# A change to a kernel

A Trainium2 kernel in Tile. Each change is traced through the code before it is run; then its result is given, and at the end why.

## The inputs

From the reference program:

~~~python
D_MODEL = 1024
BATCH = 1
SEQ = 256
DEPTH = 2
NORM_EPS = 1e-6
D_FF = 2816
CONV_CH = 1024
CONV_WIDTH = 31
SSM_D_INNER = 1024
SSM_HEAD_DIM = 64
SSM_HEADS = SSM_D_INNER // SSM_HEAD_DIM
SSM_GROUPS = 2
SSM_STATE = 128
SSM_CONV_WIDTH = 4
SSM_CHUNK = 128
SSM_XBC = SSM_D_INNER + 2 * SSM_GROUPS * SSM_STATE
HYB_IN_COLS = 2 * CONV_CH + SSM_D_INNER + SSM_XBC + SSM_HEADS
HYB_MIX_WIDTH = CONV_CH + SSM_D_INNER
ATTN_HEAD_DIM = 64
ATTN_HEADS = 8
DILATED_PATTERNS = ((128, 1), (512, 4), (2048, 16))
ATTN_GROUPS = len(DILATED_PATTERNS)
ATTN_BLOCK = 128
ATTN_QKV_COLS = 3 * ATTN_GROUPS * ATTN_HEADS * ATTN_HEAD_DIM
ATTN_OUT_WIDTH = ATTN_HEADS * ATTN_HEAD_DIM
N_EVEN = (DEPTH + 1) // 2
N_ODD = DEPTH // 2
kernel_name = 'hybrid_conv_ssd_dilated_attn_macaron'
_drawn_inputs = setup_inputs
def setup_inputs(seed: int = 0) -> dict:
    key = jax.random.key(seed)
    ks = jax.random.split(key, 20)
    def normal(k, shape, scale):
        return jax.random.normal(k, shape, jnp.float32) * scale
    x = normal(ks[0], (BATCH, SEQ, D_MODEL), 1.0)
    norm_g = 1.0 + normal(ks[1], (DEPTH, 6, D_MODEL), 0.05)
    ffn_w1 = normal(ks[2], (DEPTH, 2, D_MODEL, 2 * D_FF), D_MODEL ** -0.5)
    ffn_w2 = normal(ks[3], (DEPTH, 2, D_FF, D_MODEL), D_FF ** -0.5)
    hyb_w_in = normal(ks[4], (N_EVEN, D_MODEL, HYB_IN_COLS), D_MODEL ** -0.5)
    conv_dw_w = normal(ks[5], (N_EVEN, CONV_WIDTH, CONV_CH), CONV_WIDTH ** -0.5)
    conv_dw_b = normal(ks[6], (N_EVEN, CONV_CH), 0.02)
    conv_ln_g = 1.0 + normal(ks[7], (N_EVEN, CONV_CH), 0.05)
    conv_ln_b = normal(ks[8], (N_EVEN, CONV_CH), 0.02)
    ssm_conv_w = normal(ks[9], (N_EVEN, SSM_CONV_WIDTH, SSM_XBC), SSM_CONV_WIDTH ** -0.5)
    ssm_conv_b = normal(ks[10], (N_EVEN, SSM_XBC), 0.02)
    dt0 = jnp.exp(jax.random.uniform(ks[11], (N_EVEN, SSM_HEADS), jnp.float32, math.log(1e-3), math.log(1e-1)))
    ssm_dt_bias = dt0 + jnp.log(-jnp.expm1(-dt0))
    ssm_a_log = jnp.log(jax.random.uniform(ks[12], (N_EVEN, SSM_HEADS), jnp.float32, 1.0, 16.0))
    ssm_d = 1.0 + normal(ks[13], (N_EVEN, SSM_HEADS), 0.1)
    ssm_norm_g = 1.0 + normal(ks[14], (N_EVEN, SSM_D_INNER), 0.05)
    hyb_w_out = normal(ks[15], (N_EVEN, HYB_MIX_WIDTH, D_MODEL), HYB_MIX_WIDTH ** -0.5)
    attn_w_qkv = normal(ks[16], (N_ODD, D_MODEL, ATTN_QKV_COLS), D_MODEL ** -0.5)
    attn_w_o = normal(ks[17], (N_ODD, ATTN_OUT_WIDTH, D_MODEL), ATTN_OUT_WIDTH ** -0.5)
    return {'x': x, 'norm_g': norm_g, 'ffn_w1': ffn_w1, 'ffn_w2': ffn_w2, 'hyb_w_in': hyb_w_in, 'conv_dw_w': conv_dw_w, 'conv_dw_b': conv_dw_b, 'conv_ln_g': conv_ln_g, 'conv_ln_b': conv_ln_b, 'ssm_conv_w': ssm_conv_w, 'ssm_conv_b': ssm_conv_b, 'ssm_dt_bias': ssm_dt_bias, 'ssm_a_log': ssm_a_log, 'ssm_d': ssm_d, 'ssm_norm_g': ssm_norm_g, 'hyb_w_out': hyb_w_out, 'attn_w_qkv': attn_w_qkv, 'attn_w_o': attn_w_o}
def setup_inputs(seed=0):
    import zlib
    import numpy as np
    out = dict(_drawn_inputs(seed))
    spreads = {}
    factors = {'conv_ln_b': 5.765, 'ssm_conv_b': 2.676}
    for name, (base, spread) in spreads.items():
        noise = np.random.default_rng([zlib.crc32(name.encode()), seed]).standard_normal(out[name].shape)
        drawn = base * np.exp(spread * noise) if base else spread * noise
        out[name] = jnp.asarray(drawn.astype(out[name].dtype))
    for name, factor in factors.items():
        out[name] = (out[name] * factor).astype(out[name].dtype)
    return out
~~~

## The kernel

This version passes the check below. Parts that the changes do not touch are left out, as marked.

~~~python
from contextlib import ExitStack, contextmanager
import numpy as np
import concourse.bass as bass
import concourse.tile as tile
from concourse import mybir
from concourse._compat import with_exitstack
F32 = mybir.dt.float32
F32R = mybir.dt.float32r
BF16 = mybir.dt.bfloat16
AF = mybir.ActivationFunctionType
ALU = mybir.AluOpType
AX = mybir.AxisListType
PSUM = bass.MemoryType.PSUM
P = 128
D = 1024
DFF = 2816
SEQ = 256
NT = SEQ // P
KB = D // P
EPS = 1e-6
NCHUNK = DFF // 256
NEG = -1e30
DILATIONS = ((128, 1), (512, 4), (2048, 16))
RAW_BUFS = 2
W_BUFS = 6
AHEAD = 4
HURRY = 2000
LATE = 800
PIECE = 1024
FFN_BUFS = {"h": 8, "pr": 2, "pt": 4, "sg": 3, "a": 4, "w": 2, "t": 2}
HYB_BUFS = {"s": 14, "cv": 5, "pt": 4, "sg": 2, "a": 4, "w": 2, "t": 1, "c": 1}
ATT_BUFS = {"v": 4, "qk": 5, "s": 6, "pT": 3, "num": 2, "a": 4, "w": 2, "t": 2}
def _unit_a(cols512):
    a = cols512.reshape(KB, P, 512).transpose(1, 0, 2)
    return [a[:, 0:4].reshape(P, 2048), a[:, 4:8].reshape(P, 2048)]
def _unit_b(cols256):
    return [cols256.reshape(KB, P, 256).transpose(1, 0, 2).reshape(P, 2048)]
def _unit_k(rows256):
    return [rows256.reshape(2, P, D).transpose(1, 0, 2).reshape(P, 2048)]
def _ffn_units(w1, w2):
    def g(c):
        return w1[:, c * 256 : (c + 1) * 256]
    def u(c):
        return w1[:, DFF + c * 256 : DFF + (c + 1) * 256]
    def o(c):
        return _unit_k(w2[c * 256 : (c + 1) * 256])
# ... lines 47 to 59 left out
    def val(j):
        return w_in[:, j * 256 : (j + 1) * 256]
    def gate(j):
        return w_in[:, D + j * 256 : D + (j + 1) * 256]
# ... lines 64 to 77 left out
    def sec(s, g):
        a = s * 1536 + g * 512
        return w_qkv[:, a : a + 512]
# ... lines 81 to 91 left out
def _weight_units(i):
    w1, w2 = i["ffn_w1"], i["ffn_w2"]
    out = _ffn_units(w1[0, 0], w2[0, 0])
    out += _hyb_units(i["hyb_w_in"][0], i["hyb_w_out"][0])
    out += _ffn_units(w1[0, 1], w2[0, 1])
    out += _ffn_units(w1[1, 0], w2[1, 0])
    out += _attn_units(i["attn_w_qkv"][0], i["attn_w_o"][0])
    out += _ffn_units(w1[1, 1], w2[1, 1])
    return out
def _chan(a):
    k, c = a.shape
    return a.reshape(k, c // P, P).transpose(2, 1, 0).reshape(P, -1)
# ... lines 104 to 106 left out
    after = (p[:, None] > p[None, :]) * 1.0
    upto = (p[:, None] <= p[None, :]) * 1.0
    tabs = []
# ... lines 110 to 116 left out
C_ID, C_AFTER, C_UPTO, C_TAB = 0, P, 2 * P, 3 * P
N_TAB = 3 * 3 * P
N_CONST = C_TAB + N_TAB
H_DW, H_DB, H_LG, H_LB, H_SW, H_SB = 0, 248, 256, 264, 272, 320
N_CHAN = 332
class Kernel:
    def __init__(self, ctx, tc, x, weights, w_dt, gains, chan, heads, dt_bias, consts, out):
# ... lines 124 to 128 left out
        self.use_unit = 0
        self.units = {}
        self.bg = []
        pool = lambda name, bufs, **kw: ctx.enter_context(tc.tile_pool(name=name, bufs=bufs, **kw))
        self.raw = pool("raw", RAW_BUFS)
        self.wts = pool("wts", W_BUFS)
        self.across = pool("across", 8)
        self.gpool = pool("gpool", 2)
        self.small = pool("small", 12)
        self.keep = pool("keep", 1)
        nc = self.nc
        self.h = [self.keep.tile([P, D], F32, name=f"h{t}", tag=f"h{t}") for t in range(NT)]
        for t in range(NT):
            nc.sync.dma_start(out=self.h[t], in_=x[t * P : (t + 1) * P, :])
        cst = self.keep.tile([P, C_TAB], F32, name="cst", tag="cst")
        nc.sync.dma_start(out=cst, in_=consts[:, 0:C_TAB])
        self.cst, self.consts = cst, consts
        self.ident = cst[:, C_ID : C_ID + P]
        self.mhalf = self.keep.tile([P, 1], F32, name="mhalf", tag="mhalf")
        nc.gpsimd.memset(self.mhalf, -0.5)
        self.chan = self.keep.tile([P, N_CHAN], F32, name="chan", tag="chan")
        self.heads = self.keep.tile([P, 2, 16], F32, name="heads", tag="heads")
        self.dt_bias = self.keep.tile([16, 1], F32, name="dtb", tag="dtb")
        self.in_small = (chan, heads, dt_bias, w_dt)
    def nm(self, s):
        self.n += 1
        return f"{s}_{self.n}"
    def slot(self, shape, dt=F32, tag="s"):
        return self.phase_sb.tile(shape, dt, name=self.nm(tag), tag=tag, bufs=self.bufs[tag])
    @contextmanager
    def phase(self, name, bufs):
        self.bufs = bufs
        with self.tc.tile_pool(name=self.nm(name), bufs=1, reuse_waits="tile") as sb:
            with self.tc.tile_pool(name=self.nm(name), bufs=1, space=PSUM, reuse_waits="tile") as ps:
                self.phase_sb, self.phase_ps = sb, ps
                yield
    def sm(self, cols, tag=""):
        return self.small.tile([P, cols], F32, name=self.nm("m"), tag=f"m{cols}{tag}", bufs=4 if tag else 12)
    def ps(self, shape, tag="w"):
        return self.phase_ps.tile(shape, F32, name=self.nm("p" + tag), tag=tag, bufs=self.bufs[tag])
    def across_tile(self, tag, dt=F32, shape=(P, 512)):
        return self.across.tile(list(shape), dt, name=self.nm(tag), tag=tag, bufs=8 if tag == "x" else 2)
    def acc_tile(self):
        return [self.ps([P, 512], "a") for _ in range(2)]
    def gain(self, i):
        g = self.gpool.tile([P, D], F32, name=self.nm("g"), tag="g")
        self.nc.sync.dma_start(out=g, in_=self.gains[i : i + 1, :].partition_broadcast(P).rearrange("p a d -> p (a d)"))
        return g
    def split(self, hi, lo, src):
        self.nc.scalar.activation(hi, src, AF.Copy)
        self.nc.vector.tensor_tensor(out=lo, in0=src, in1=hi.bitcast(F32), op=ALU.subtract)
    def prefetch(self, upto):
        while self.next_unit < min(upto, self.weights.shape[0]):
            i = self.next_unit
            raw = self.raw.tile([P, 2048], F32, name=self.nm("raw"), tag="raw")
            self.nc.sync.dma_start(out=raw, in_=self.weights[i])
            hi = self.wts.tile([P, 2048], F32R, name=self.nm("wh"), tag="wh")
            lo = self.wts.tile([P, 2048], F32R, name=self.nm("wl"), tag="wl")
            with self.tc.high_priority(offset=-LATE):
                for c in range(0, 2048, PIECE):
                    self.split(hi[:, c : c + PIECE], lo[:, c : c + PIECE], raw[:, c : c + PIECE])
            self.units[i] = (hi, lo)
            self.next_unit += 1
    def unit(self, inner):
        i = self.use_unit
        self.use_unit += 1
        self.prefetch(i + 1 + AHEAD)
        hi, lo = self.units.pop(i)
        r = lambda a: a.rearrange("p (k n) -> p k n", n=inner)
        return r(hi), r(lo)
    def mm3(self, out, a, b, start, stop):
        mm = self.nc.tensor.matmul
        mm(out, a[0], b[0], start=start, stop=False)
        mm(out, a[0], b[1], start=False, stop=False)
        mm(out, a[1], b[0], start=False, stop=stop)
    def transposed_tile(self):
        pair = lambda: [self.across_tile("x", F32R, [P, NT, 2, P]) for _ in range(KB // 2)]
        return pair(), pair()
    def xa(self, xT, t, kb):
        return tuple(part[kb // 2][:, t, kb % 2, :] for part in xT)
    def xb(self, xT, kb):
        return tuple(part[kb // 2][:, :, kb % 2, :] for part in xT)
    def tok_major(self, ps_half, xT, t, units):
        for kb in range(KB):
            hi, lo = units[kb // 4]
            k = kb % 4
            self.mm3(ps_half, self.xa(xT, t, kb), (hi[:, k, :], lo[:, k, :]), kb == 0, kb == KB - 1)
    def feat_major(self, ps, xT, unit, blk):
        o = ps.rearrange("p (t n) -> p t n", t=NT)
        hi, lo = unit
        for kb in range(KB):
            w = tuple(a[:, kb, blk * P : (blk + 1) * P] for a in (hi, lo))
            x = self.xb(xT, kb)
            mm = self.nc.tensor.matmul
            mm(o, w[0], x[0], start=kb == 0, stop=False)
            mm(o, w[0], x[1], start=False, stop=False)
            mm(o, w[1], x[0], start=False, stop=kb == KB - 1)
    def acc_pairs(self, acc, lhs, unit, kk, start, stop):
        hi, lo = unit
        for hf in range(2):
            c = slice(hf * 512, (hf + 1) * 512)
            self.mm3(acc[hf], lhs, (hi[:, kk, c], lo[:, kk, c]), start, stop)
    def to_transposed(self, src, hi_of, lo_of, n):
        nc = self.nc
        for q in range(n // 4):
            ps = self.ps([P, 4, P], "t")
            for k in range(4):
                nc.tensor.transpose(ps[:, k, :], src[q][:, k * P : (k + 1) * P], self.ident)
            for j in range(2):
                nc.scalar.activation(hi_of(2 * q + j), ps[:, 2 * j : 2 * j + 2, :], AF.Copy)
            for j in range(2):
                nc.vector.tensor_tensor(out=lo_of(2 * q + j), in0=ps[:, 2 * j : 2 * j + 2, :], in1=hi_of(2 * q + j).bitcast(F32), op=ALU.subtract)
    def rstd(self, sums, eps, tag=""):
        nc = self.nc
        v = self.sm(1, tag)
        nc.vector.tensor_scalar(v, sums[:, 0:1], sums[:, 1:2], eps, ALU.add, ALU.add)
        r = self.sm(1, tag)
        nc.gpsimd.tensor_tensor(out=r, in0=v, in1=self.mhalf, op=ALU.pow)
        return r
    def sumsq(self, acc, src, scale):
        junk = self.gpool.tile([P, 512], BF16, name=self.nm("j"), tag="junk")
        self.nc.scalar.activation(junk, src, AF.Square, scale=scale, accum_out=acc)
    def post_pre(self, t, y, half, gpost, gpre, xT, last=False):
        with self.tc.high_priority(offset=HURRY):
            self._post_pre(t, y, half, gpost, gpre, xT, last)
    def _post_pre(self, t, y, half, gpost, gpre, xT, last):
        nc = self.nc
        f = 2.0 if half else 1.0
        h = self.h[t]
        hs = [slice(hf * 512, (hf + 1) * 512) for hf in range(2)]
        yg = [self.across_tile(f"y{t}") for _ in range(2)]
        if y is not None:
            ss = self.sm(2, t)
            for hf in range(2):
                self.sumsq(ss[:, hf : hf + 1], y[hf], f / 32.0)
                if hf == 1:
                    r = self.rstd(ss, f * f * EPS, t)
                nc.vector.tensor_tensor(out=yg[hf], in0=y[hf], in1=gpost[:, hs[hf]], op=ALU.mult)
        s2 = self.sm(2, t) if gpre is not None else None
        for hf in range(2):
            if y is not None:
                nc.vector.scalar_tensor_tensor(out=h[:, hs[hf]], in0=yg[hf], scalar=r, in1=h[:, hs[hf]], op0=ALU.mult, op1=ALU.add)
            if last:
                nc.sync.dma_start(out=self.out[t * P : (t + 1) * P, hs[hf]], in_=h[:, hs[hf]])
# ... lines 273 to 280 left out
        self.to_transposed(yg, lambda j: xT[0][j][:, t], lambda j: xT[1][j][:, t], KB)
    def gated_tok(self, xT, func, consume):
        nc = self.nc
        units = [[self.unit(512), self.unit(512)] for _ in range(2)]
        prods = []
        for t in range(NT):
            row = []
            for c in range(2):
                ps = self.ps([P, 512])
                self.tok_major(ps, xT, t, units[c])
                row.append(self.gate_mul(ps, func))
            prods.append(row)
        for c in range(2):
            pt = self.ps([P, NT, 2, P], "t")
            for t in range(NT):
                for b in range(2):
                    nc.tensor.transpose(pt[:, t, b, :], prods[t][c][:, b * P : (b + 1) * P], self.ident)
            consume(c, pt.rearrange("p t b n -> p b t n"))
    def gate_mul(self, ps, func, out=None):
        if out is None:
            out = self.slot([P, 256], tag="pt")
        sg = self.slot([P, 256], tag="sg")
        self.nc.scalar.activation(sg, ps[:, 0:256], func)
        self.nc.vector.tensor_tensor(out=out, in0=sg, in1=ps[:, 256:512], op=ALU.mult)
        return out
    def gated_feat(self, xT, func, tag):
        first, second = self.unit(256), self.unit(256)
        out = self.slot([P, 2, SEQ], tag=tag)
        for b in range(2):
            ps = self.ps([P, 512])
            self.feat_major(ps[:, 0:256], xT, first, b)
            self.feat_major(ps[:, 256:512], xT, second, b)
            self.gate_mul(ps, func, out[:, b, :])
        return out
    def ffn(self, xT, done):
        nc = self.nc
        hid = {}
        def hid_tile(c):
            hid[c] = tuple(self.slot([P, NT, 2, P], F32R, "h") for _ in range(2))
            return tuple(a.rearrange("p t b n -> p b t n") for a in hid[c])
        def consume(c, src):
            hi, lo = hid_tile(c)
            nc.scalar.activation(hi, src, AF.Copy)
            nc.vector.tensor_tensor(out=lo, in0=src, in1=hi.bitcast(F32), op=ALU.subtract)
        self.gated_tok(xT, AF.Silu, consume)
        acc = [None, None]
        def down(c, t, unit):
            if acc[t] is None:
                acc[t] = self.acc_tile()
            for b in range(2):
                self.acc_pairs(acc[t], (hid[c][0][:, t, b, :], hid[c][1][:, t, b, :]), unit, b, c == 0 and b == 0, c == NCHUNK - 1 and b == 1)
        for c in range(2, NCHUNK):
            pr = self.gated_feat(xT, AF.Silu, "pr")
            hi, lo = hid_tile(c)
            self.split(hi, lo, pr.rearrange("p b (t n) -> p b t n", t=NT))
            ready = [0, 1] if c == 2 else [c - 1] if c <= NCHUNK - 3 else []
            for d in ready:
                unit = self.unit(D)
                for t in range(NT):
# ... lines 340 to 345 left out
    def hybrid(self, xT, done):
        nc = self.nc
        chan = self.chan
        src_chan, src_heads, src_dtb, src_wdt = self.in_small
        glu = []
        def consume(c, src):
            g = self.slot([P, 2, SEQ], tag="cv")
            nc.scalar.activation(g.rearrange("p b (t n) -> p b t n", t=NT), src, AF.Copy)
            glu.append(g)
        self.gated_tok(xT, AF.Sigmoid, consume)
        for c in (2, 3):
            glu.append(self.gated_feat(xT, AF.Sigmoid, "cv"))
        def long_conv():
            out = []
            for j in range(4):
                acc = self.ps([P, 2, SEQ], "c")
                for b in range(2):
                    ct = 2 * j + b
                    w = chan[:, H_DW + ct * 31 : H_DW + ct * 31 + 31]
                    nc.scalar.activation(acc[:, b, :], glu[j][:, b, :], AF.Identity, bias=chan[:, H_DB + ct : H_DB + ct + 1], scale=w[:, 30:31])
                for s in range(1, 31):
                    for b in range(2):
                        w = chan[:, H_DW + (2 * j + b) * 31 + 30 - s :][:, 0:1]
                        nc.vector.scalar_tensor_tensor(out=acc[:, b, s:], in0=glu[j][:, b, : SEQ - s], scalar=w, in1=acc[:, b, s:], op0=ALU.mult, op1=ALU.add)
                o = self.slot([P, 2, SEQ], tag="cv")
                nc.scalar.activation(o, acc, AF.Copy)
                out += [o[:, 0, :], o[:, 1, :]]
            return out
# ... lines 374 to 389 left out
        pd, pt = self.ps([P, SEQ]), self.ps([P, NT * 16])
# ... lines 391 to 401 left out
        N = NT * 16
        xr = self.sm(N)
        nc.vector.tensor_copy(out=xr, in_=pt)
        V = nc.vector
# ... lines 406 to 421 left out
        after = self.cst[:, C_AFTER : C_AFTER + P]
        upto = self.cst[:, C_UPTO : C_UPTO + P]
        cb = self.slot([P, NT, 2, P])
        for t in range(NT):
            pc = self.ps([P, 2, P])
            for g in range(2):
                nc.tensor.matmul(pc[:, g, :], bT[:, g, t * P : (t + 1) * P], cT[:, g, t * P : (t + 1) * P], start=True, stop=True)
            V.tensor_tensor(out=cb[:, t], in0=pc, in1=upto.unsqueeze(1).to_broadcast([P, 2, P]), op=ALU.mult)
        pb, pg = self.ps([P, 2, P]), self.ps([P, 16])
        for g in range(2):
            nc.tensor.transpose(pb[:, g, :], bT[:, g, 0:P], self.ident)
        nc.tensor.matmul(pg, upto, a[:, 16:32], start=True, stop=True)
        b0 = self.slot([P, 2, P])
        V.tensor_copy(out=b0, in_=pb)
        grow = self.sm(16)
        nc.scalar.activation(grow, pg, AF.Exp, scale=-1.0)
        scale0 = self.sm(16)
        def decays(t, g):
            out = []
            for k in (2 * g, 2 * g + 1):
                am = self.slot([P, 4, P])
                nc.gpsimd.tensor_tensor(
                    out=am,
# ... lines 445 to 458 left out
            return out
        xs = [[None, None] for _ in range(NT)]
        for half in range(2):
            px = [self.ps([P, 512], "a") for _ in range(NT)]
            for j in (2 * half, 2 * half + 1):
                xc = xbc_pair(j)
                for b in range(2):
                    for t in range(NT):
                        c = (j % 2) * 2 + b
                        nc.tensor.transpose(px[t][:, c * P : (c + 1) * P], xc[:, b, t * P : (t + 1) * P], self.ident)
            for t in range(NT):
                xs[t][half] = self.slot([P, 512])
                nc.scalar.activation(xs[t][half], px[t], AF.Copy)
        def by_head(vec, n=8):
            return vec.unsqueeze(2).to_broadcast([P, n, 64])
        def heads_view(ap):
            return ap.rearrange("p (h c) -> p h c", c=64)
        zu = [[self.unit(512), self.unit(512)] for _ in range(2)]
        zs = []
        for t in range(NT):
            row = []
            for c in range(2):
                ps = self.ps([P, 512])
                self.tok_major(ps, xT, t, zu[c])
                z = self.across_tile(f"y{t}")
                nc.scalar.activation(z, ps, AF.Silu)
                row.append(z)
            zs.append(row)
        gy = self.gain(12)
        ybT = [[self.across_tile("x", F32R, [P, NT, 2, P]) for _ in range(4)] for _ in range(2)]
        st = [None, None]
        for t in range(NT):
            ss = self.sm(2)
            for g in range(2):
                hs = slice(8 * g, 8 * g + 8)
                lt = decays(t, g)
                y = xs[t][g]
                py = self.ps([P, 512], "a")
                for hh in range(8):
                    nc.tensor.matmul(py[:, hh * 64 : (hh + 1) * 64], lt[hh // 4][:, hh % 4, :], y[:, hh * 64 : (hh + 1) * 64], start=True, stop=True)
                if t == 0:
                    xk = self.slot([P, 512])
# ... lines 501 to 507 left out
                if t == 1:
                    po = self.ps([P, 512])
                    nc.tensor.matmul(po, cT[:, g, P : 2 * P], st[g], start=True, stop=True)
                    yo = self.slot([P, 512])
                    V.tensor_tensor(out=heads_view(yo), in0=heads_view(po), in1=by_head(grow[:, hs]), op=ALU.mult)
                    V.tensor_tensor(out=y, in0=y, in1=yo, op=ALU.add)
                V.tensor_tensor(out=y, in0=y, in1=zs[t][g], op=ALU.mult)
                self.sumsq(ss[:, g : g + 1], y, 1 / 32.0)
            r = self.rstd(ss, EPS)
            for g in range(2):
                V.scalar_tensor_tensor(out=xs[t][g], in0=xs[t][g], scalar=r, in1=gy[:, g * 512 : (g + 1) * 512], op0=ALU.mult, op1=ALU.mult)
            self.to_transposed(xs[t], lambda j: ybT[0][j][:, t], lambda j: ybT[1][j][:, t], KB)
        acc = [None] * NT
        def out_unit(src, j, t, unit, start, stop):
            for b in range(2):
                self.acc_pairs(acc[t], self.xa(src, t, 2 * j + b), unit, b, start and b == 0, stop and b == 1)
        for t in range(NT):
            acc[t] = self.acc_tile()
        for j in range(4):
            unit = self.unit(D)
            for t in range(NT):
                out_unit(ybT, j, t, unit, j == 0, False)
        hid = long_conv()
        cn = []
        for t in range(NT):
            s1 = self.sm(2)
            c = [self.slot([P, 512]) for _ in range(2)]
            for g in range(2):
                pl = self.ps([P, 512])
                for b in range(4):
                    nc.tensor.transpose(pl[:, b * P : (b + 1) * P], hid[4 * g + b][:, t * P : (t + 1) * P], self.ident)
                nc.scalar.activation(c[g], pl, AF.Identity, accum_out=s1[:, g : g + 1])
            nm = self.sm(1)
            V.tensor_scalar(nm, s1[:, 0:1], s1[:, 1:2], -1.0 / D, ALU.add, ALU.mult)
            s2 = self.sm(2)
            for g in range(2):
                V.tensor_scalar(c[g], c[g], nm, None, ALU.add)
                self.sumsq(s2[:, g : g + 1], c[g], 1 / 32.0)
            r = self.rstd(s2, EPS)
            for g in range(2):
                V.tensor_scalar(c[g], c[g], r, None, ALU.mult)
            cn.append(c)
        yaT = [[self.slot([P, NT, 2, P], F32R) for _ in range(4)] for _ in range(2)]
        for t in range(NT):
            for q in range(2):
                pl = self.ps([P, 4, P], "t")
                for k in range(4):
                    nc.tensor.transpose(pl[:, k, :], cn[t][q][:, k * P : (k + 1) * P], self.ident)
                for j in range(2):
                    sl = self.slot([P, 2, P])
                    for b in range(2):
                        k = 4 * q + 2 * j + b
                        nc.scalar.activation(sl[:, b, :], pl[:, 2 * j + b, :], AF.Silu, bias=chan[:, H_LB + k : H_LB + k + 1], scale=chan[:, H_LG + k : H_LG + k + 1])
                    self.split(yaT[0][2 * q + j][:, t], yaT[1][2 * q + j][:, t], sl)
        unit = self.unit(D)
        for t in range(NT):
            out_unit(yaT, 0, t, unit, False, False)
        tail = [(j, self.unit(D)) for j in (1, 2, 3)]
        for t in range(NT):
# ... lines 567 to 569 left out
    def load_small(self):
        nc = self.nc
        chan, heads, dtb, wdt = self.in_small
        nc.sync.dma_start(out=self.chan, in_=chan)
        nc.sync.dma_start(out=self.heads, in_=heads.partition_broadcast(P))
        nc.sync.dma_start(out=self.dt_bias, in_=dtb)
        raw = self.keep.tile([P, KB, 16], F32, name="wdt", tag="wdt")
        nc.sync.dma_start(out=raw, in_=wdt)
        self.wdt = tuple(self.keep.tile([P, KB, 16], F32R, name=n, tag=n) for n in ("wdth", "wdtl"))
        self.split(self.wdt[0], self.wdt[1], raw)
    def attention(self, xT, done):
        nc = self.nc
        V = nc.vector
        vs = [None] * 3
        tabs = self.phase_sb.tile([P, N_TAB], F32, name="tabs", tag="tabs", bufs=1)
        nc.sync.dma_start(out=tabs, in_=self.consts[:, C_TAB:])
        def values(groups):
            units = [[self.unit(512), self.unit(512)] for _ in groups]
            for t in range(NT):
                for i, g in enumerate(groups):
                    ps = self.ps([P, 512])
                    self.tok_major(ps, xT, t, units[i])
                    v = self.slot([P, 512], tag="v")
                    nc.scalar.activation(v, ps, AF.Copy)
                    vs[g] = (vs[g] or []) + [v]
        def proj(scale):
            tiles = []
            for _ in range(2):
                unit = self.unit(256)
                o = self.slot([P, 2, SEQ], tag="qk")
                for b in range(2):
                    ps = self.ps([P, SEQ])
                    self.feat_major(ps, xT, unit, b)
                    nc.scalar.activation(o[:, b, :], ps, AF.Copy, scale=scale)
                tiles.append(o)
            return tiles
        top = [None] * NT
        den = [None] * NT
        num = [None] * NT
        def softmax(g, qT, kT):
            probs = []
            for t in range(NT):
                nk = (t + 1) * P
                per = 4 // (t + 1)
                tab0 = g * 3 * P + (P if t else 0)
                tab = tabs[:, tab0 : tab0 + nk]
                mx = self.sm(8)
                tiles = {}
                mxv = mx.rearrange("p (b r) -> p b r", r=2)
                for i in range(4 // per):
                    ps = [self.ps([P, per, nk], "a") for _ in range(2)]
                    for j in range(per):
                        b = i * per + j
                        for r in range(2):
                            rows = slice(r * 64, r * 64 + 64)
                            q = qT[b // 2][rows, b % 2, t * P : (t + 1) * P]
                            k = kT[b // 2][rows, b % 2, 0:nk]
                            nc.tensor.matmul(ps[r][:, j, :], q, k, start=True, stop=True)
                    for r in range(2):
                        s = self.slot([P, per, nk])
                        for j in range(per):
                            hd = 2 * (i * per + j) + r
                            V.scalar_tensor_tensor(out=s[:, j, :], in0=tab, scalar=2.0 ** -(hd + 1), in1=ps[r][:, j, :], op0=ALU.mult, op1=ALU.add)
                            tiles[hd] = s[:, j, :]
                        V.tensor_reduce(out=mxv[:, i * per : (i + 1) * per, r], in_=s, axis=AX.X, op=ALU.max)
                if top[t] is not None:
                    V.tensor_tensor(out=mx, in0=mx, in1=top[t], op=ALU.max)
                nmx = self.sm(8)
                V.tensor_scalar(nmx, mx, -1.0, None, ALU.mult)
                old = None
                if top[t] is not None:
                    old = self.sm(8)
                    V.tensor_tensor(out=old, in0=top[t], in1=mx, op=ALU.subtract)
                    nc.scalar.activation(old, old, AF.Exp)
                sums = self.sm(8)
                for hd in range(8):
                    s = tiles[hd]
                    nc.scalar.activation(s, s, AF.Exp, bias=nmx[:, hd : hd + 1], accum_out=sums[:, hd : hd + 1])
                if old is not None:
                    nd = self.sm(8)
                    V.tensor_tensor(out=nd, in0=den[t], in1=old, op=ALU.mult)
                    V.tensor_tensor(out=nd, in0=nd, in1=sums, op=ALU.add)
                    den[t] = nd
                else:
                    den[t] = sums
                top[t] = mx
                probs.append((tiles, old))
            return probs
        def weigh(g, probs):
            for t in range(NT):
                tiles, old = probs[t]
                nb = t + 1
                pT = []
                for i in range(2 * nb):
                    ps = self.ps([P, 4, P], "t")
                    for j in range(4):
                        idx = i * 4 + j
                        hd, kb = idx // nb, idx % nb
                        nc.tensor.transpose(ps[:, j, :], tiles[hd][:, kb * P : (kb + 1) * P], self.ident)
                    s = self.slot([P, 4, P], tag="pT")
                    nc.scalar.activation(s, ps, AF.Copy)
                    pT.append(s)
                po = self.ps([P, 512], "a")
                for hd in range(8):
                    for kb in range(nb):
                        idx = hd * nb + kb
                        nc.tensor.matmul(po[:, hd * 64 : (hd + 1) * 64], pT[idx // 4][:, idx % 4, :], vs[g][kb][:, hd * 64 : (hd + 1) * 64], start=kb == 0, stop=kb == nb - 1)
                if num[t] is None:
                    num[t] = self.slot([P, 512], tag="num")
                    nc.scalar.activation(num[t], po, AF.Copy)
                else:
                    hv = num[t].rearrange("p (h c) -> p h c", c=64)
                    V.tensor_tensor(out=hv, in0=hv, in1=old.unsqueeze(2).to_broadcast([P, 8, 64]), op=ALU.mult)
                    V.tensor_tensor(out=num[t], in0=num[t], in1=po, op=ALU.add)
        values([0, 1])
        p = []
        for g in range(3):
            qT = proj(0.125)
            kT = proj(1.0)
            p.append(softmax(g, qT, kT))
            if g:
                weigh(g - 1, p[g - 1])
        values([2])
        weigh(2, p[2])
        oT = [[self.across_tile("x", F32R, [P, NT, 2, P]) for _ in range(2)] for _ in range(2)]
        for t in range(NT):
            r = self.sm(8)
            V.reciprocal(out=r, in_=den[t])
            hv = num[t].rearrange("p (h c) -> p h c", c=64)
            V.tensor_tensor(out=hv, in0=hv, in1=r.unsqueeze(2).to_broadcast([P, 8, 64]), op=ALU.mult)
            self.to_transposed([num[t]], lambda j: oT[0][j][:, t], lambda j: oT[1][j][:, t], 4)
        units = [self.unit(D) for _ in range(2)]
        for t in range(NT):
            acc = self.acc_tile()
            for j in range(2):
                for b in range(2):
                    self.acc_pairs(acc, self.xa(oT, t, 2 * j + b), units[j], b, j == 0 and b == 0, j == 1 and b == 1)
            done(t, acc)
    def run(self):
        stages = [
            (self.ffn, FFN_BUFS),
            (self.hybrid, HYB_BUFS),
            (self.ffn, FFN_BUFS),
            (self.ffn, FFN_BUFS),
            (self.attention, ATT_BUFS),
            (self.ffn, FFN_BUFS),
        ]
        xT = None
        for i, (stage, bufs) in enumerate(stages):
            half = stage == self.ffn
            with self.phase(stage.__name__, bufs):
                if xT is None:
                    xT = self.transposed_tile()
                    g = self.gain(0)
                    self.prefetch(2)
                    for t in range(NT):
                        self.post_pre(t, None, False, None, g, xT)
                    self.load_small()
                box = {}
                def done(t, y):
                    last = i == len(stages) - 1
                    if t == 0:
                        box["post"] = self.gain(2 * i + 1)
                        box["pre"] = None if last else self.gain(2 * i + 2)
                        box["x"] = None if last else self.transposed_tile()
                    self.post_pre(t, y, half, box["post"], box["pre"], box["x"], last=last)
                stage(xT, done)
                xT = box["x"]
@with_exitstack
def tile_hybrid_blocks(ctx: ExitStack, tc: tile.TileContext, *args):
    Kernel(ctx, tc, *args).run()
def kernel(**inputs):
    import concourse.bacc as bacc
    from concourse.bass_utils import run_bass_kernel_spmd
    i = {k: np.asarray(v) for k, v in inputs.items()}
    units = np.stack(_weight_units(i))
    arrays = {
        "x": i["x"].reshape(SEQ, D),
        "weights": units,
        "w_dt": i["hyb_w_in"][0][:, 4608:].reshape(KB, P, 16).transpose(1, 0, 2),
# ... lines 750 to 767 left out
    for name, a in arrays.items():
        feed[f"in_{name}"] = np.ascontiguousarray(a)
        args.append(nc.dram_tensor(f"in_{name}", a.shape, F32, kind="ExternalInput").ap())
    args.append(nc.dram_tensor("out_0", (SEQ, D), F32, kind="ExternalOutput").ap())
# ... lines 772 to 776 left out
~~~

## The check

Each version is built for the chip and then run in the instruction-level simulator with its race detector on. The run must end, and the outputs must be finite and agree with the reference within bounds. A version can fail by a data race, a semaphore race, a deadlock, NaN or inf, wrong values, a read of memory that it has not written, or a refusal by the build. The simulator fills memory that was never written with NaN and refuses most reads of bytes that still belong to an earlier tile. Tile gives a tile its slot at its first write; tiles of one tag take their slots in the order in which the code first writes them, while other ready work may be reordered; a deadlock over slots is found when the kernel is built. The race detector takes semaphore waits and drains, with what follows from them, as order. Queue order serves between TensorE's matmuls and transposes, except in the row-tile case below; on another engine it does not order a compute instruction's write after an earlier compute instruction's read, whatever the distance. It also counts as data races, when nothing orders them, two engines on one PSUM bank and 32-partition quadrant, reads included; two matmuls from different row tiles of one tiling mode into one bank and quadrant; and two Pool instructions in which different Q7 cores both read or both write the same 16 partitions, the cores being counted from each operand's start partition. A wait on an engine's compute instruction covers its earlier compute instructions. Most reads of SBUF or PSUM bytes last written under another tensor's name are refused, padding included.

## Change 1, to the kernel above

~~~diff
--- before.py
+++ after.py
@@ -1,4 +1,4 @@
-from contextlib import ExitStack, contextmanager
+from contextlib import ExitStack
 import numpy as np
 import concourse.bass as bass
 import concourse.tile as tile
@@ -27,9 +27,8 @@
 HURRY = 2000
 LATE = 800
 PIECE = 1024
-FFN_BUFS = {"h": 8, "pr": 2, "pt": 4, "sg": 3, "a": 4, "w": 2, "t": 2}
-HYB_BUFS = {"s": 14, "cv": 5, "pt": 4, "sg": 2, "a": 4, "w": 2, "t": 1, "c": 1}
-ATT_BUFS = {"v": 4, "qk": 5, "s": 6, "pT": 3, "num": 2, "a": 4, "w": 2, "t": 2}
+SB_BUFS = {"s": 10, "v": 4, "cv": 5, "pt": 4, "sg": 2, "x": 8, "y0": 2, "y1": 2}
+PS_BUFS = {"a": 4, "w": 2, "t": 1, "c": 1}
 def _unit_a(cols512):
     a = cols512.reshape(KB, P, 512).transpose(1, 0, 2)
     return [a[:, 0:4].reshape(P, 2048), a[:, 4:8].reshape(P, 2048)]
@@ -132,7 +131,8 @@
         pool = lambda name, bufs, **kw: ctx.enter_context(tc.tile_pool(name=name, bufs=bufs, **kw))
         self.raw = pool("raw", RAW_BUFS)
         self.wts = pool("wts", W_BUFS)
-        self.across = pool("across", 8)
+        self.slots = pool("slots", 1)
+        self.psum = pool("psum", 1, space=PSUM)
         self.gpool = pool("gpool", 2)
         self.small = pool("small", 12)
         self.keep = pool("keep", 1)
@@ -154,20 +154,11 @@
         self.n += 1
         return f"{s}_{self.n}"
     def slot(self, shape, dt=F32, tag="s"):
-        return self.phase_sb.tile(shape, dt, name=self.nm(tag), tag=tag, bufs=self.bufs[tag])
-    @contextmanager
-    def phase(self, name, bufs):
-        self.bufs = bufs
-        with self.tc.tile_pool(name=self.nm(name), bufs=1, reuse_waits="tile") as sb:
-            with self.tc.tile_pool(name=self.nm(name), bufs=1, space=PSUM, reuse_waits="tile") as ps:
-                self.phase_sb, self.phase_ps = sb, ps
-                yield
+        return self.slots.tile(shape, dt, name=self.nm(tag), tag=tag, bufs=SB_BUFS[tag])
     def sm(self, cols, tag=""):
         return self.small.tile([P, cols], F32, name=self.nm("m"), tag=f"m{cols}{tag}", bufs=4 if tag else 12)
     def ps(self, shape, tag="w"):
-        return self.phase_ps.tile(shape, F32, name=self.nm("p" + tag), tag=tag, bufs=self.bufs[tag])
-    def across_tile(self, tag, dt=F32, shape=(P, 512)):
-        return self.across.tile(list(shape), dt, name=self.nm(tag), tag=tag, bufs=8 if tag == "x" else 2)
+        return self.psum.tile(shape, F32, name=self.nm("p" + tag), tag=tag, bufs=PS_BUFS[tag])
     def acc_tile(self):
         return [self.ps([P, 512], "a") for _ in range(2)]
     def gain(self, i):
@@ -202,7 +193,7 @@
         mm(out, a[0], b[1], start=False, stop=False)
         mm(out, a[1], b[0], start=False, stop=stop)
     def transposed_tile(self):
-        pair = lambda: [self.across_tile("x", F32R, [P, NT, 2, P]) for _ in range(KB // 2)]
+        pair = lambda: [self.slot([P, NT, 2, P], F32R, "x") for _ in range(KB // 2)]
         return pair(), pair()
     def xa(self, xT, t, kb):
         return tuple(part[kb // 2][:, t, kb % 2, :] for part in xT)
@@ -228,10 +219,10 @@
         for hf in range(2):
             c = slice(hf * 512, (hf + 1) * 512)
             self.mm3(acc[hf], lhs, (hi[:, kk, c], lo[:, kk, c]), start, stop)
-    def to_transposed(self, src, hi_of, lo_of, n):
+    def to_transposed(self, src, hi_of, lo_of, n, banks="tc"):
         nc = self.nc
         for q in range(n // 4):
-            ps = self.ps([P, 4, P], "t")
+            ps = self.ps([P, 4, P], banks[q])
             for k in range(4):
                 nc.tensor.transpose(ps[:, k, :], src[q][:, k * P : (k + 1) * P], self.ident)
             for j in range(2):
@@ -256,7 +247,7 @@
         f = 2.0 if half else 1.0
         h = self.h[t]
         hs = [slice(hf * 512, (hf + 1) * 512) for hf in range(2)]
-        yg = [self.across_tile(f"y{t}") for _ in range(2)]
+        yg = [self.slot([P, 512], tag=f"y{t}") for _ in range(2)]
         if y is not None:
             ss = self.sm(2, t)
             for hf in range(2):
@@ -303,9 +294,9 @@
         self.nc.scalar.activation(sg, ps[:, 0:256], func)
         self.nc.vector.tensor_tensor(out=out, in0=sg, in1=ps[:, 256:512], op=ALU.mult)
         return out
-    def gated_feat(self, xT, func, tag):
+    def gated_feat(self, xT, func):
         first, second = self.unit(256), self.unit(256)
-        out = self.slot([P, 2, SEQ], tag=tag)
+        out = self.slot([P, 2, SEQ], tag="cv")
         for b in range(2):
             ps = self.ps([P, 512])
             self.feat_major(ps[:, 0:256], xT, first, b)
@@ -316,7 +307,7 @@
         nc = self.nc
         hid = {}
         def hid_tile(c):
-            hid[c] = tuple(self.slot([P, NT, 2, P], F32R, "h") for _ in range(2))
+            hid[c] = tuple(self.slot([P, NT, 2, P], F32R) for _ in range(2))
             return tuple(a.rearrange("p t b n -> p b t n") for a in hid[c])
         def consume(c, src):
             hi, lo = hid_tile(c)
@@ -330,7 +321,7 @@
             for b in range(2):
                 self.acc_pairs(acc[t], (hid[c][0][:, t, b, :], hid[c][1][:, t, b, :]), unit, b, c == 0 and b == 0, c == NCHUNK - 1 and b == 1)
         for c in range(2, NCHUNK):
-            pr = self.gated_feat(xT, AF.Silu, "pr")
+            pr = self.gated_feat(xT, AF.Silu)
             hi, lo = hid_tile(c)
             self.split(hi, lo, pr.rearrange("p b (t n) -> p b t n", t=NT))
             ready = [0, 1] if c == 2 else [c - 1] if c <= NCHUNK - 3 else []
@@ -354,7 +345,7 @@
             glu.append(g)
         self.gated_tok(xT, AF.Sigmoid, consume)
         for c in (2, 3):
-            glu.append(self.gated_feat(xT, AF.Sigmoid, "cv"))
+            glu.append(self.gated_feat(xT, AF.Sigmoid))
         def long_conv():
             out = []
             for j in range(4):
@@ -431,7 +422,7 @@
         for g in range(2):
             nc.tensor.transpose(pb[:, g, :], bT[:, g, 0:P], self.ident)
         nc.tensor.matmul(pg, upto, a[:, 16:32], start=True, stop=True)
-        b0 = self.slot([P, 2, P])
+        b0 = self.slot([P, 2, P], tag="pt")
         V.tensor_copy(out=b0, in_=pb)
         grow = self.sm(16)
         nc.scalar.activation(grow, pg, AF.Exp, scale=-1.0)
@@ -467,7 +458,7 @@
                         c = (j % 2) * 2 + b
                         nc.tensor.transpose(px[t][:, c * P : (c + 1) * P], xc[:, b, t * P : (t + 1) * P], self.ident)
             for t in range(NT):
-                xs[t][half] = self.slot([P, 512])
+                xs[t][half] = self.slot([P, 512], tag="v")
                 nc.scalar.activation(xs[t][half], px[t], AF.Copy)
         def by_head(vec, n=8):
             return vec.unsqueeze(2).to_broadcast([P, n, 64])
@@ -480,12 +471,12 @@
             for c in range(2):
                 ps = self.ps([P, 512])
                 self.tok_major(ps, xT, t, zu[c])
-                z = self.across_tile(f"y{t}")
+                z = self.slot([P, 512], tag=f"y{t}")
                 nc.scalar.activation(z, ps, AF.Silu)
                 row.append(z)
             zs.append(row)
         gy = self.gain(12)
-        ybT = [[self.across_tile("x", F32R, [P, NT, 2, P]) for _ in range(4)] for _ in range(2)]
+        ybT = [[self.slot([P, NT, 2, P], F32R, "x") for _ in range(4)] for _ in range(2)]
         st = [None, None]
         for t in range(NT):
             ss = self.sm(2)
@@ -516,7 +507,7 @@
             r = self.rstd(ss, EPS)
             for g in range(2):
                 V.scalar_tensor_tensor(out=xs[t][g], in0=xs[t][g], scalar=r, in1=gy[:, g * 512 : (g + 1) * 512], op0=ALU.mult, op1=ALU.mult)
-            self.to_transposed(xs[t], lambda j: ybT[0][j][:, t], lambda j: ybT[1][j][:, t], KB)
+            self.to_transposed(xs[t], lambda j: ybT[0][j][:, t], lambda j: ybT[1][j][:, t], KB, "tt")
         acc = [None] * NT
         def out_unit(src, j, t, unit, start, stop):
             for b in range(2):
@@ -531,7 +522,7 @@
         cn = []
         for t in range(NT):
             s1 = self.sm(2)
-            c = [self.slot([P, 512]) for _ in range(2)]
+            c = [self.slot([P, 512], tag="v") for _ in range(2)]
             for g in range(2):
                 pl = self.ps([P, 512])
                 for b in range(4):
@@ -554,7 +545,7 @@
                 for k in range(4):
                     nc.tensor.transpose(pl[:, k, :], cn[t][q][:, k * P : (k + 1) * P], self.ident)
                 for j in range(2):
-                    sl = self.slot([P, 2, P])
+                    sl = self.slot([P, 2, P], tag="pt")
                     for b in range(2):
                         k = 4 * q + 2 * j + b
                         nc.scalar.activation(sl[:, b, :], pl[:, 2 * j + b, :], AF.Silu, bias=chan[:, H_LB + k : H_LB + k + 1], scale=chan[:, H_LG + k : H_LG + k + 1])
@@ -581,8 +572,6 @@
         nc = self.nc
         V = nc.vector
         vs = [None] * 3
-        tabs = self.phase_sb.tile([P, N_TAB], F32, name="tabs", tag="tabs", bufs=1)
-        nc.sync.dma_start(out=tabs, in_=self.consts[:, C_TAB:])
         def values(groups):
             units = [[self.unit(512), self.unit(512)] for _ in groups]
             for t in range(NT):
@@ -596,7 +585,7 @@
             tiles = []
             for _ in range(2):
                 unit = self.unit(256)
-                o = self.slot([P, 2, SEQ], tag="qk")
+                o = self.slot([P, 2, SEQ], tag="cv")
                 for b in range(2):
                     ps = self.ps([P, SEQ])
                     self.feat_major(ps, xT, unit, b)
@@ -608,11 +597,12 @@
         num = [None] * NT
         def softmax(g, qT, kT):
             probs = []
+            tabs = self.slot([P, 3 * P])
+            nc.sync.dma_start(out=tabs, in_=self.consts[:, C_TAB + g * 3 * P : C_TAB + (g + 1) * 3 * P])
             for t in range(NT):
                 nk = (t + 1) * P
                 per = 4 // (t + 1)
-                tab0 = g * 3 * P + (P if t else 0)
-                tab = tabs[:, tab0 : tab0 + nk]
+                tab = tabs[:, t * P : t * P + nk]
                 mx = self.sm(8)
                 tiles = {}
                 mxv = mx.rearrange("p (b r) -> p b r", r=2)
@@ -661,12 +651,12 @@
                 nb = t + 1
                 pT = []
                 for i in range(2 * nb):
-                    ps = self.ps([P, 4, P], "t")
+                    ps = self.ps([P, 4, P], "tc"[i % 2])
                     for j in range(4):
                         idx = i * 4 + j
                         hd, kb = idx // nb, idx % nb
                         nc.tensor.transpose(ps[:, j, :], tiles[hd][:, kb * P : (kb + 1) * P], self.ident)
-                    s = self.slot([P, 4, P], tag="pT")
+                    s = self.slot([P, 4, P], tag="s")
                     nc.scalar.activation(s, ps, AF.Copy)
                     pT.append(s)
                 po = self.ps([P, 512], "a")
@@ -675,7 +665,7 @@
                         idx = hd * nb + kb
                         nc.tensor.matmul(po[:, hd * 64 : (hd + 1) * 64], pT[idx // 4][:, idx % 4, :], vs[g][kb][:, hd * 64 : (hd + 1) * 64], start=kb == 0, stop=kb == nb - 1)
                 if num[t] is None:
-                    num[t] = self.slot([P, 512], tag="num")
+                    num[t] = self.slot([P, 512], tag=f"y{t}")
                     nc.scalar.activation(num[t], po, AF.Copy)
                 else:
                     hv = num[t].rearrange("p (h c) -> p h c", c=64)
@@ -686,12 +676,12 @@
         for g in range(3):
             qT = proj(0.125)
             kT = proj(1.0)
-            p.append(softmax(g, qT, kT))
             if g:
                 weigh(g - 1, p[g - 1])
+            p.append(softmax(g, qT, kT))
         values([2])
         weigh(2, p[2])
-        oT = [[self.across_tile("x", F32R, [P, NT, 2, P]) for _ in range(2)] for _ in range(2)]
+        oT = [[self.slot([P, NT, 2, P], F32R, "x") for _ in range(2)] for _ in range(2)]
         for t in range(NT):
             r = self.sm(8)
             V.reciprocal(out=r, in_=den[t])
@@ -707,34 +697,30 @@
             done(t, acc)
     def run(self):
         stages = [
-            (self.ffn, FFN_BUFS),
-            (self.hybrid, HYB_BUFS),
-            (self.ffn, FFN_BUFS),
-            (self.ffn, FFN_BUFS),
-            (self.attention, ATT_BUFS),
-            (self.ffn, FFN_BUFS),
+            (self.ffn, True),
+            (self.hybrid, False),
+            (self.ffn, True),
+            (self.ffn, True),
+            (self.attention, False),
+            (self.ffn, True),
         ]
-        xT = None
-        for i, (stage, bufs) in enumerate(stages):
-            half = stage == self.ffn
-            with self.phase(stage.__name__, bufs):
-                if xT is None:
-                    xT = self.transposed_tile()
-                    g = self.gain(0)
-                    self.prefetch(2)
-                    for t in range(NT):
-                        self.post_pre(t, None, False, None, g, xT)
-                    self.load_small()
-                box = {}
-                def done(t, y):
-                    last = i == len(stages) - 1
-                    if t == 0:
-                        box["post"] = self.gain(2 * i + 1)
-                        box["pre"] = None if last else self.gain(2 * i + 2)
-                        box["x"] = None if last else self.transposed_tile()
-                    self.post_pre(t, y, half, box["post"], box["pre"], box["x"], last=last)
-                stage(xT, done)
-                xT = box["x"]
+        xT = self.transposed_tile()
+        g = self.gain(0)
+        self.prefetch(2)
+        for t in range(NT):
+            self.post_pre(t, None, False, None, g, xT)
+        self.load_small()
+        for i, (stage, half) in enumerate(stages):
+            box = {}
+            def done(t, y):
+                last = i == len(stages) - 1
+                if t == 0:
+                    box["post"] = self.gain(2 * i + 1)
+                    box["pre"] = None if last else self.gain(2 * i + 2)
+                    box["x"] = None if last else self.transposed_tile()
+                self.post_pre(t, y, half, box["post"], box["pre"], box["x"], last=last)
+            stage(xT, done)
+            xT = box["x"]
 @with_exitstack
 def tile_hybrid_blocks(ctx: ExitStack, tc: tile.TileContext, *args):
     Kernel(ctx, tc, *args).run()
~~~

### Trace

1. The hunks in order.
- The import of `contextmanager` goes.
- The three per-phase dicts become `SB_BUFS` (s 10, v 4, cv 5, pt 4, sg 2, x 8, y0 2, y1 2) and `PS_BUFS` (a 4, w 2, t 1, c 1).
- Pool `across` becomes `slots` (SBUF) and `psum`, both open for the whole kernel.
- `slot` and `ps` draw from them; `phase` and `across_tile` go.
- `transposed_tile`, `ybT`, `oT`: tag "x" in `slots`. `yg`, `z`: tags y0, y1.
- `to_transposed` takes `banks="tc"`; the hybrid's call passes "tt".
- `gated_feat` always uses "cv"; FFN `hid` moves from "h" to "s".
- Hybrid: `b0` and `sl` to "pt"; `xs` and `c` to "v".
- Attention: `proj` to "cv"; `tabs` is loaded per group into an "s" tile; `weigh` alternates "t" and "c"; `pT` goes to "s", `num` to `y{t}`; `weigh(g - 1)` moves before `softmax(g)`.
- `run` loses the phases.

2. Space. PSUM: 4+2+1+1 = 8 banks, each tile at most 2 KiB per partition, and the Trainium skill's "PSUM — Partial Sum Buffer" gives 8 banks. SBUF in bytes per partition: slots s 20480, v 8192, cv 10240, pt 4096, sg 2048, x 16384, y 8192, in all 69632. The old hybrid phase held s 28672, cv 10240, pt 4096, sg 2048, plus across 24576, also 69632. Raw 16384, wts 98304, gpool 10240, keep about 12800 and small about 4500 are unchanged. The new total equals the largest old phase, so it fits.

3. Do "t" and "c" with one bank each deadlock? In `to_transposed`, q=0 takes "t" and q=1 takes "c"; each is read by two ScalarE copies and two subtracts that need only their "x" targets. With `n` = 4 only `banks[0]` is used. In `gated_tok`, `pt` for c=1 waits on `consume(0)`, which in the FFN needs two free "s" tiles, and ten exist. In `weigh`, i=2 waits for the copy at i=0, which needs an "s" slot; step 8 counts those.

4. FFN "s". `hid` had 8 slots and has 10. The peak is chunks 7 to 10 at most, 8 tiles. `pr` had 2 slots and has 5. "sg" falls from 3 to 2; each `sg` is read by the next multiply in `gate_mul`, so it frees at once. Lines 340 to 345 are left out.

5. Hybrid "v", four slots. `xs` is four tiles, last read by `to_transposed(xs[t], ..., "tt")`. `c` is four tiles, first written after those reads in code order. The `vs` tiles of attention come much later. No reader of `xs` depends on `c`, which closes it.

6. Hybrid "pt". Four `prods` are read by the transposes in `gated_tok`; then `b0` takes a slot. Its reader lies in lines 501 to 507, left out; it sits in the t loop, before the eight `sl` tiles, each freed by its `split`. "sl" is [P, 2, P] fp32, 1024 bytes, the size of the tag.

7. Hybrid "s", 14 down to 10. Five long-lived tiles (four `xs`, `b0`) leave the tag, and later four `c` and the `sl` tiles. `yaT` needs 8 at once, within 10. Part of the SSM section (`decays`, `xbc_pair`) is left out, so the exact count cannot be formed; the visible relief is 5 against a cut of 4.

8. Attention "s". `softmax(0)`: `tabs`; t=0 has per=4, one i, two `s`; t=1 has per=2, two i, four `s`. That is 7 tiles; `tabs` frees after the last `scalar_tensor_tensor`, leaving 6. `weigh(0)` at t=0 writes 2 `pT` (at most 8 live), and the two t=0 score tiles free after their transposes. At t=1, four score tiles plus four `pT` make at most 8. `softmax(1)` then follows with 7 more, all waiting only on earlier work. The same holds for g=2. The peak stays under 10.

9. Table index. Old offset for group g: `g*384 + (P if t else 0)`. New: the DMA source starts at `C_TAB + g*384`, and the view at `t * P`, width `nk`: 0:128 for t=0, 128:384 for t=1. The columns are the same, and the DMA writes all 384 before the read.

10. "cv" in attention. `proj` for g=0 writes 4 tiles, read by `softmax(0)`. For g=1 the first tile takes slot five and the others wait on the matmuls of `softmax(0)`, which come earlier. `weigh` reads none of them. `softmax(g)` reads `top` and `den` only, and `weigh(g - 1)` reads `old` from `p[g - 1]`, so the swap keeps the values. The m8 tag sees the same order of tiles with shorter lives for `old`.

11. `vs` on "v": four tiles from `values([0, 1])`; `values([2])` waits for `weigh(0)`, earlier in code. No cycle forms.

12. `num` on `y{t}`. The preceding `yg` pair of tag y0 comes from the previous stage's `done(0)` and is last read by `to_transposed(yg, ...)`, which writes this stage's `xT`. `num[0]` takes a y0 slot in `weigh(0)` and is last read by `to_transposed([num[0]], ...)`. Could the next `yg` pair block? `done(0)` needs two y0 slots; one is free, and the other frees once `oT` is formed, which precedes the `acc` matmuls that `yg` depends on. The same runs for y1.

13. "x" in attention: `xT` holds all 8; `oT` needs 4 after `values([2])` has read `xT`; `box["x"]` needs 8, four of them after the last matmul on `oT`. For t=0, `to_transposed` writes the hi tiles 0, 1, lo tiles 0, 1, then waits for t=1's matmuls. Do those matmuls sit behind a blocked transpose? q=0 and q=1 take "t" and "c", so all eight transposes of t=0 can issue; t=1's `acc` has its own two "a" banks. The transposes of t=1 follow its matmuls. Two banks serve here as the old "t": 2 did, and the matmuls wait on no evacuation. In the hybrid the call formerly had one "t" bank and gains "c", free after `long_conv`.

14. Races. All reuse goes through pool slots, whose waits Tile generates; the removed phases took only `reuse_waits="tile"` with them. Every "c" tile is fully written by transposes before it is read. No new operand type or engine appears.

15. Weighing. No certain fault was found. The riskiest new access is `num[t]` sharing `y{t}` with the next `yg` pair, closed by `to_transposed([num[t]], ...)` preceding the output matmuls. The remaining doubt is a slot deadlock in the hybrid's "s" tag, whose count rests partly on omitted lines. The version is expected to pass.

Verdict before the run: it passes the check (chance of passing: 72 in 100).

### Result

The version passed the check.

## Why change 1 passed

A near version deadlocked:

~~~text
DeadlockException: Deadlock detected!
Tile g_1461_10686 (needed by I-10687, InstDMACopy from kernel.py::166) is waiting for a slot of tag 'g' of pool 'gpool' (bufs=2); all of that tag's slots are held by g_1249_8977, g_1250_8979.
Tile pt_1138_8312 (needed by I-8313, InstMatmult from kernel.py::658) is waiting for a slot of tag 't' of pool 'psum' (bufs=1); all of that tag's slots are held by pt_1132_8287.
Tile pc_1140_8319 (needed by I-8320, InstMatmult from kernel.py::658) is waiting for a slot of tag 'c' of pool 'psum' (bufs=1); all of that tag's slots are held by pc_1134_8294.
[cut]
~~~

From that version to this one:

~~~diff
--- before.py
+++ after.py
@@ -677,7 +677,7 @@
             qT = proj(0.125)
             kT = proj(1.0)
-            p.append(softmax(g, qT, kT))
             if g:
                 weigh(g - 1, p[g - 1])
+            p.append(softmax(g, qT, kT))
         values([2])
         weigh(2, p[2])
~~~

The place that the moved line decides is tag "s" in `attention`, where the change puts `tabs`, the score tiles and `pT` together on `"s": 10`. The rule: a tile keeps its slot until its last access, and, by the check's slot rule, tiles of one tag are first written in code order. One `softmax` writes `tabs`, last read by its last `scalar_tensor_tensor`, and 2 + 4 score tiles, whose last readers are the transposes in `weigh`.

With `weigh(g - 1, p[g - 1])` before `p.append(softmax(g, qT, kT))`, `weigh` starts with 6 tiles held. It adds 2 `pT` at t=0. At t=1 it holds at most 4 score tiles and 4 `pT`. The peak is at most 8.

In the near version `softmax(1)` comes first, so its `tabs` and 6 score tiles need slots before the first `pT`, while group 0 holds 6. The transposes of `weigh(0)` at t=0 can fill the "t" and "c" banks and free two of those, which still leaves 4 + 1 + 6 = 11 tiles for 10 slots. The last score tile gets no slot, so `tabs` is not freed and the `pT` copies cannot run. The single "t" and "c" banks stay held, and the t=1 transposes that would free group 0's other four tiles wait. The message shows `pt_1138_8312` waiting behind `pt_1132_8287` and `pc_1140_8319` behind `pc_1134_8294`. By the hunk headers line 658 is the transpose in `weigh`, and the numbers in the names fit a held pair from t=0 and a waiting pair from t=1; the "s" wait is not printed before the cut, and the 'g' wait is likely downstream.

The kernel before the change had the near version's order. There `pT` had its own tag (`"pT": 3`), so `weigh(0)` could drain the 6 "s" slots.

On a chip. No chip run of this version is shown, and a pass in the simulator leaves that open.

The trace in hindsight. Step 8 decided it: 6 score tiles plus 2 `pT`, then 4 plus 4, a peak of at most 8 in 10 slots. It never noted that this count depends on the moved `weigh` line, and step 15 named `num[t]` as the riskiest access instead.

Step 2 is false in "The new total equals the largest old phase". The old attention phase held v 8192, qk 10240, s 12288, pT 6144, num 4096 and tabs 4608, in all 45568, and with across 70144, so the new total is 512 bytes below the largest; its conclusion stands. Step 14 is false in "Every "c" tile is fully written by transposes": in `long_conv` the "c" tile `acc` is first written by `nc.scalar.activation`, which covers all its columns, so nothing unwritten is read.

Steps 4, 6 and 7 rested on left-out lines. The pass settles step 7's doubt over the hybrid's "s" count.

To carry over. When a change merges tags so that a consumer's output tiles share slots with the tiles it frees, count the live tiles in code order at the consumer's first write. Check that no second producer call stands between the producer and that consumer, or that the slots hold its tiles as well.
